# A change to a kernel

A Trainium2 kernel in Tile. Each change is traced through the code before it is run; then its result is given, and at the end why.

## The inputs

From the reference program:

~~~python
D_MODEL = 2048
BATCH = 1
SEQ = 256
DEPTH = 1
GRID_W = 64
WIN_H = 8
WIN_W = 16
Q_BLOCK = 128
HEAD_DIM = 128
NA_WIDTH = D_MODEL // 2
NA_HEADS = NA_WIDTH // HEAD_DIM
SSM_WIDTH = D_MODEL // 4
SSM_CH = 16
SSM_GROUPS = SSM_WIDTH // SSM_CH
SSM_STATE = 64
MEM_WIDTH = D_MODEL // 4
MEM_HEADS = 4
MEM_HEAD_DIM = MEM_WIDTH // MEM_HEADS
N_MEM = 256
MIX_WIDTH = NA_WIDTH + SSM_WIDTH + MEM_WIDTH
IN_WIDTH = 3 * NA_WIDTH + SSM_WIDTH + MEM_WIDTH
D_FF = 4 * D_MODEL
EPS = 1e-6
DT_MIN = 1e-3
DT_MAX = 1e-1
LAM_RE_MAX = -1e-4
kernel_name = "hybrid_natten_s5_memory_block"
_first_inputs = setup_inputs
_narrow_inputs = setup_inputs
~~~

The reference program's inputs, by name, type and shape:

~~~text
x: float32 [1, 256, 2048]
mem: float32 [1, 256, 2048]
norm_mix_pre: float32 [1, 2048]
w_in: float32 [1, 2048, 4096]
na_rpb: float32 [1, 8, 15, 31]
ssm_lam_re: float32 [1, 2, 32, 64]
ssm_lam_im: float32 [1, 2, 32, 64]
ssm_log_dt: float32 [1, 2, 32]
ssm_b_re: float32 [1, 2, 32, 64, 16]
ssm_b_im: float32 [1, 2, 32, 64, 16]
ssm_c_re: float32 [1, 2, 32, 16, 64]
ssm_c_im: float32 [1, 2, 32, 16, 64]
ssm_d: float32 [1, 32, 16]
w_glu: float32 [1, 512, 512]
b_glu: float32 [1, 512]
mem_norm: float32 [1, 2048]
w_mem_kv: float32 [1, 2048, 1024]
out_norm_na: float32 [1, 1024]
out_norm_ssm: float32 [1, 512]
out_norm_mem: float32 [1, 512]
w_out: float32 [1, 2048, 2048]
norm_mix_post: float32 [1, 2048]
norm_mlp_pre: float32 [1, 2048]
w_ff1: float32 [1, 2048, 8192]
w_ff2: float32 [1, 8192, 2048]
norm_mlp_post: float32 [1, 2048]
~~~

## The kernel

This version passes the check below. Parts that the changes do not touch are left out, as marked.

~~~python
import math
from contextlib import ExitStack
import numpy as np
import concourse.bass as bass
import concourse.tile as tile
from concourse import mybir
from concourse._compat import with_exitstack
from concourse.masks import make_identity
F32 = mybir.dt.float32
F32R = mybir.dt.float32r
I32 = mybir.dt.int32
AF = mybir.ActivationFunctionType
ALU = mybir.AluOpType
AX = mybir.AxisListType
PSUM = bass.MemoryType.PSUM
S = 256
D = 2048
KT = D // 128
DFF = 4 * D
GRID_W = 64
WIN_H = 8
WIN_W = 16
NAH = 8
MEMH = 4
EPS = 1e-6
LAM_RE_MAX = -1e-4
NB = S // 4
LEV = 6
SCALE = 128 ** -0.5
MASKED = -3.0e38
CH = 8
G1 = 6
HALF = DFF // 2 // 128
LASTK = 12
MARGIN = 200.0
MARGIN1 = 1200.0
SH_V = 1e9
SH_G = 500.0
BACK_V, BACK_G, BACK_A, BACK_TREE = 2600.0, 4000.0, 3000.0, 1700.0
WARM0, WARM1 = 7, 10
SUM_LAG = 5000.0
LAM_BACK = 900.0
GLU_AT = 2
V_PRE, V_MEM, V_NA, V_SSM, V_MO, V_POST, V_MLP, V_BGLU, V_D, NV = 0, 16, 32, 40, 44, 48, 64, 80, 84, 88
def plan():
    p = []
    def k_outer(m, cols, rows=KT):
        for k in range(rows):
            p.extend((m, k, c) for c in cols)
    def out_outer(m, cols, ks):
        for c in cols:
            p.extend((m, k, c) for k in ks)
# ... lines 53 to 61 left out
    for ks in (range(12, 16), range(8), range(8, 12)):
        for o in range(4):
            if o == GLU_AT and len(ks) == 8:
                out_outer("w_glu", range(4), range(4))
            for k in ks:
# ... lines 67 to 79 left out
def stream(mats):
    p = plan()
    out = np.empty((len(p) // CH, 128, CH, 128), np.float32)
    flat = {n: w.reshape(w.shape[0] // 128, 128, w.shape[1] // 128, 128) for n, w in mats.items()}
    for i, (m, k, c) in enumerate(p):
        out[i // CH, :, i % CH, :] = flat[m][k, :, c, :]
    return out.reshape(len(p) // CH, 128, CH * 128)
@with_exitstack
def hybrid_kernel(ctx: ExitStack, tc: tile.TileContext, A: dict, out: bass.AP, dbg=None):
    nc = tc.nc
    ctx.enter_context(tc.manual_schedule())
    mult, add, sub = ALU.mult, ALU.add, ALU.subtract
    clk = dict(V=0.0, G=0.0, A=0.0, E=0.0)
    chain = [None, 0.0]
    def book(e, cost):
        t = max(clk[e], clk["E"])
        if chain[0] is not None and chain[0] != e:
            t = max(t, chain[1])
        clk[e] = t + cost
        if chain[0] is not None:
            chain[:] = [e, t + cost + MARGIN]
    class Engine:
        def __init__(self, e, raw):
            self.e, self.raw = e, raw
        def __getattr__(self, name):
            f = getattr(self.raw, name)
            e = self.e
            def call(o, *a, **kw):
# ... lines 108 to 110 left out
                if e == "E":
# ... lines 112 to 116 left out
                    else:
                        c = max(n, 128) * 1.69 * (0.31 if m == 32 else 1.0) if n > 4 else 110.0
                elif name == "tensor_reduce":
                    c = 80 + 1.04 * a[0].shape[1] * a[0].shape[2]
                elif e == "A":
                    c = (205 + 0.83 * n + (80 if isinstance(kw.get("scale"), bass.AP) or "bias" in kw else 0)
                         + (186 if "accum_out" in kw else 0))
                elif e == "V":
                    c = (72 if n > 64 else 140) + n * {"tensor_copy": 0.52, "reciprocal": 8.0, "tensor_tensor_scan": 1.04,
                                   "tensor_scalar": 0.76, "memset": 0.3}.get(name, 1.04)
                else:
                    c = 155 + n * {"tensor_scalar": 0.9, "memset": 0.0, "tensor_copy": 1.6}.get(name, 2.1)
                if e == "V" and n > 64 and name == "tensor_tensor" and any(
                        abs(x.ap[-1][0]) >= 4 for x in (o, a[0]) if x.ap[-1][1] > 1):
                    c += 0.9 * n
# ... lines 132 to 134 left out
    V, G, ACT, PE = (Engine(e, r) for e, r in zip("VGAE", (nc.vector, nc.gpsimd, nc.scalar, nc.tensor)))
    const = ctx.enter_context(tc.tile_pool(name="const", bufs=1))
    wpool = ctx.enter_context(tc.tile_pool(name="wpool", bufs=3))
    small = ctx.enter_context(tc.tile_pool(name="small", bufs=4))
    ps = ctx.enter_context(tc.tile_pool(name="ps", bufs=1, space=PSUM))
    def acc():
        return ps.tile([128, 512], F32, name="acc", tag="bank", bufs=6)
    def att():
        return ps.tile([128, 512], F32, name="att", tag="bank", bufs=6)
    def big():
        return ps.tile([128, 1024], F32, name="big", tag="big", bufs=1)
    def tt(eng, o, a, b, op):
        eng.tensor_tensor(o, a, b, op=op)
    def stt(o, a, s, b, op0, op1):
        V.scalar_tensor_tensor(o, a, s, b, op0=op0, op1=op1)
    def ts(o, a, s1, op0, s2=None, op1=None, eng=None):
        if op1 is None:
            (eng or V).tensor_scalar(o, a, s1, None, op0=op0)
        else:
            (eng or V).tensor_scalar(o, a, s1, s2, op0=op0, op1=op1)
    def act(o, i, f=AF.Copy, **kw):
        ACT.activation(o, i, f, **kw)
    def split_task(h, l, src, g):
        act(h, src, AF.Copy, scale=g)
        yield
        stt(l, src, g, h.bitcast(F32), mult, sub)
    def split(h, l, src, g):
        act(h, src, AF.Copy, scale=g)
        stt(l, src, g, h.bitcast(F32), mult, sub)
    BD2 = const.tile([128, 2, 6, 128], F32, name="BD2")
    V.memset(BD2.rearrange("p a b c -> p (a b c)"), 0.0)
    BD = BD2[:, 0]
    vecs = const.tile([128, NV], F32, name="vecs")
    nc.scalar.dma_start(vecs, A["vecs"])
    dummy = small.tile([128, 2], F32, name="dummy", bufs=1)
    act(dummy, BD[:, 0, 0:2], AF.Exp)
    lam = const.tile([128, 3, 32], F32, name="lam")
    nc.scalar.dma_start(lam, A["lam"])
    def keep_warm(p, n):
        for _ in range(n):
            PE.matmul(p[:, 0:128], BD[:, 0, :], BD[:, 1, :], start=True, stop=True, skip_group_check=True)
    keep_warm(acc(), WARM0)
    ident = const.tile([128, 128], F32, name="ident")
    make_identity(nc, ident)
    ones = const.tile([128, 2], F32, name="ones")
    G.memset(ones, 1.0)
    mhalf = const.tile([128, 2], F32, name="mhalf")
    G.memset(mhalf, -0.5)
    pmask = const.tile([128, 2], F32, name="pmask")
    V.tensor_reduce(pmask, ident.rearrange("p (a j c) -> p j a c", a=4, j=2), axis=AX.XY, op=add)
    def col(base, i=0):
        return vecs[:, base + i:base + i + 1]
    tasks = []
    BACK = dict(V=BACK_V, G=BACK_G, A=BACK_A, v=BACK_TREE)
    def spawn(gen, pri=1, uses="VA", after=None):
        i = sum(1 for t in tasks if t[0] <= pri)
        tasks.insert(i, [pri, gen, clk[after] + MARGIN + MARGIN1 if after else clk["E"], uses])
        return gen
    def live(gen):
        return any(t[1] is gen for t in tasks)
    def step(t):
        chain[:] = ["", clk["E"]]
        try:
            more = next(t[1])
            t[2] = clk["E"] if more or not chain[0] else chain[1] + (MARGIN1 if t[0] <= 1 else 0.0)
        except StopIteration:
            tasks[:] = [u for u in tasks if u is not t]
            more = False
        chain[0] = None
        return more
    def tick():
        for t in list(tasks):
            more = t[2] <= clk["E"]
            while more and all(clk[e.upper()] - clk["E"] < BACK[e] for e in t[3]):
                more = step(t)
    def drain(g):
        while live(g):
            me = next(t for t in tasks if t[1] is g)
            was = dict(clk)
            clk["E"] = max(clk["E"], me[2])
            step(me)
            if clk == was:
                for t in list(tasks):
                    if t is not me:
                        step(t)
                if clk == was:
                    clk["E"] += 500.0
    def after(ns):
        t = clk["E"] + ns
        while clk["E"] < t:
            yield
    def wait_for(g):
        while live(g):
            yield
    def done(e):
        t = clk[e] + MARGIN
        while clk["E"] < t:
            yield
    wsrc = A["w"]
    NCHUNK = wsrc.shape[0]
    AHEAD, PREF = 2, 3
# ... lines 236 to 246 left out
    def cuts(c):
        return [0, 256, 512, CH * 128] if c == 0 else [0, CH * 128]
    def w_dma(upto):
        while W.nd <= min(upto, NCHUNK - 1):
            c = W.nd
            for f in before_dma.pop(c, ()):
                f()
            W.raw[c] = wpool.tile([128, CH * 128], F32, name="wraw", tag="wraw", bufs=3)
            for a, b in zip(cuts(c), cuts(c)[1:]):
                nc.sync.dma_start(W.raw[c][:, a:b], wsrc[c][:, a:b])
            W.nd += 1
    def conv_high(c):
        w_dma(c)
        for f in before_conv.pop(c, ()):
            f()
        keep = LASTK // 2 if c >= NCHUNK - LASTK // 2 else 0
        W.con[c] = tuple((hold[0] if keep else wpool).tile([128, CH * 128], F32R, name=n, tag=n, bufs=keep or 3)
                         for n in ("wh", "wl"))
        if c:
            act(W.con[c][0], W.raw[c])
    def conv_low(c):
        h, l = W.con[c]
        r = W.raw.pop(c)
        for a, b in zip(cuts(c), cuts(c)[1:]):
            if c == 0:
                act(h[:, a:b], r[:, a:b])
            tt(V, l[:, a:b], r[:, a:b], h[:, a:b].bitcast(F32), sub)
        W.end[c] = max(clk["A"], clk["V"])
        w_dma(c + PREF)
    def w_conv(upto):
        while W.nv <= min(upto, NCHUNK - 1):
            conv_high(W.nv)
            conv_low(W.nv)
            W.nv += 1
# ... lines 281 to 296 left out
    def mm3(o, wh, wl, xh, xl, start, stop):
        PE.matmul(o, wh, xh, start=start, stop=False, skip_group_check=True)
        PE.matmul(o, wh, xl, start=False, stop=False, skip_group_check=True)
        PE.matmul(o, wl, xh, start=False, stop=stop, skip_group_check=True)
    def mm_tok(o, fh, fl, wh, wl, start, stop):
        PE.matmul(o, fh, wh, start=start, stop=False, skip_group_check=True)
        PE.matmul(o, fh, wl, start=False, stop=False, skip_group_check=True)
        PE.matmul(o, fl, wh, start=False, stop=stop, skip_group_check=True)
    def rms(srcs, inv, name, bank=att, bcast=True, root=None, copy=True):
        v = small.tile([128, 2], F32, name="rv", tag="rv")
# ... lines 307 to 316 left out
        r = const.tile([128, 2], F32, name="rs_" + name)
# ... lines 318 to 329 left out
        b = const.tile([128, 256], F32, name="rb_" + name, tag="rb", bufs=3)
# ... lines 331 to 333 left out
    def run(g):
        while True:
            try:
                next(g)
            except StopIteration as e:
                return e.value
    def rsqrt(r, v):
        h = small.tile([128, 2], I32, name="rh", tag="rh")
        y = small.tile([128, 2], F32, name="ry", tag="ry")
        t = small.tile([128, 2], F32, name="rt", tag="rt")
        ts(h, v.bitcast(I32), 1, ALU.logical_shift_right)
        ts(y.bitcast(I32), h, -1.0, mult, 1597463007.0, add)
        ts(v, v, 0.5, mult)
        for i in range(3):
            tt(V, t, y, y, mult)
            stt(t, t, 1.0 if i < 2 else -1.0, v, mult, mult)
            stt(r if i == 2 else y, t, -1.5 if i < 2 else 1.5, y, add, mult)
    def rsqrt_pool(r, v):
        n = v.shape[1]
        y = small.tile([128, 2], F32, name="ry", tag="ry")[:, 0:n]
        t = small.tile([128, 2], F32, name="rt", tag="rt")[:, 0:n]
        tt(G, y, v, mhalf[:, 0:n], ALU.pow)
        tt(V, t, y, y, mult)
        stt(t, t, -0.5, v, mult, mult)
        stt(r, t, 1.5, y, add, mult)
    A1 = ExitStack()
    A2 = ExitStack()
    a1 = A1.enter_context(tc.tile_pool(name="a1", bufs=1, side="left"))
    a2 = A2.enter_context(tc.tile_pool(name="a2", bufs=1, side="right"))
    xH = a1.tile([128, KT, 256], F32R, name="xH", tag="x16", bufs=2)
    xL = a1.tile([128, KT, 256], F32R, name="xL", tag="x16", bufs=2)
    xst, mst = {}, {}
    sums = {}
    def x_in(k0, k1):
        q = k0 // 8
        if q not in xst:
            xst[q] = a2.tile([128, 8, 256], F32, name="xst", tag="AB", bufs=2)
        nc.sync.dma_start(xst[q][:, k0 - 8 * q:k1 - 8 * q, :], A["xT"][:, k0:k1, :])
    def m_in(q):
        mst[q] = a1.tile([128, 4, 256], F32, name="mst", tag="xst", bufs=2)
        nc.sync.dma_start(mst[q], A["memT"][:, 4 * q:4 * q + 4, :])
    def sumsq(name, src, eng=None, **kw):
        if name not in sums:
            sums[name] = a1.tile([128, 256], F32, name="sum_" + name, tag="sums", bufs=2)
            act(sums[name], src, AF.Square, **kw)
            return
        q = a1.tile([128, 256], F32, name="sq", tag="sq", bufs=2)
        act(q, src, AF.Square, **kw)
        tt(G, sums[name], sums[name], q, add)
    def x_prep(k):
        src = xst[k // 8][:, k % 8, :]
        split(xH[:, k, :], xL[:, k, :], src, col(V_PRE, k))
    tokst, part = {}, {}
    TOK = D // 2
    def tok_in(name, i):
        tokst[name, i] = a1.tile([128, TOK], F32, name="tokst", tag="v", bufs=2)
        t, h = i // 2, i % 2
        nc.sync.dma_start(tokst[name, i], A[name][:, t, h * TOK:(h + 1) * TOK])
    def tok_sum(name, i):
        if name not in part:
            part[name] = small.tile([128, 2, 2], F32, name="part_" + name, bufs=1)
        t, h = i // 2, i % 2
        q = tokst.pop((name, i))
        act(q, q, AF.Square, accum_out=part[name][:, t, h:h + 1])
    memS = {}
    def m_prep(k):
        src = mst[k // 4][:, k % 4, :]
        m = a1.tile([128, 2, 256], F32R, name="memS", tag="asb", bufs=4)
        memS[k] = m
        split(m[:, 0, :], m[:, 1, :], src, col(V_MEM, k))
    def at(table, c, f, *a):
        table.setdefault(c, []).append(lambda: f(*a))
# ... lines 406 to 420 left out
    def t32(name):
        return const.tile([128, 32], F32, name=name)
    lr, th, lbr, lbi, cfr, cfi = (t32(n) for n in ("lr", "th", "lbr", "lbi", "cfr", "cfi"))
    pw = a2.tile([128, LEV, 3, 32], F32, name="pw")
    def s32(name):
        return small.tile([128, 32], F32, name=name, tag=name, bufs=1)
    def gs(eng, o, a, s1, op0, s2=None, op1=None):
        if s2 is None and eng is G:
            s2, op1 = 0.0, add
        lam_ops[eng.e].append(lambda: ts(o, a, s1, op0, s2, op1, eng=eng))
    def gt(eng, o, a, b, op):
        lam_ops[eng.e].append(lambda: tt(eng, o, a, b, op))
    def gst(eng, o, a, c, b, op0, op1):
        if eng is V:
            lam_ops["V"].append(lambda: stt(o, a, c, b, op0, op1))
        else:
            u = s32("u")
            gs(G, u, a, c, op0)
            gt(G, o, u, b, op1)
    def horner(eng, p, x, cs):
        gs(eng, p, x, cs[0], mult)
        for c in cs[1:]:
            gst(eng, p, p, c, x, add, mult)
    def nearest(eng, k, x, f):
        gs(eng, k, x, f, mult, 12582912.0, add)
        gs(eng, k, k, -12582912.0, add)
    def minus(eng, r, x, k, parts):
        for i, c in enumerate(parts):
            gst(eng, r, k, -c, x if i == 0 else r, mult, add)
    def exp32(o, x):
        t, n, r = s32("et"), s32("ek"), s32("er")
        ni = small.tile([128, 32], I32, name="eni", tag="eni", bufs=1)
        gs(V, o, x, 88.0, ALU.min, -87.0, ALU.max)
        nearest(V, n, o, 1.4426950408889634)
        minus(V, r, o, n, (0.693359375, -2.12194440054690583e-4))
        gs(V, ni, n, 127.0, add, 8388608.0, mult)
        horner(V, t, r, [1.0 / math.factorial(i) for i in range(7, 0, -1)])
        gst(V, o, t, 1.0, ni.bitcast(F32), add, mult)
    lam_ops = dict(V=[], G=[])
    def lam_list():
        LR, LI, LD = lam[:, 0, :], lam[:, 1, :], lam[:, 2, :]
# ... lines 462 to 521 left out
    def lam_task(e):
        if e == "V":
            lam_list()
        else:
            yield from until(lambda: den_done)
        for f in lam_ops[e]:
            f()
            while clk[e] > clk["E"] + LAM_BACK:
                yield
    W0, CC, XS = {}, {}, {}
    def bcd(x, u0, n, k):
        return x[:, 8 * u0:8 * (u0 + n)][:, None, :, None].to_broadcast([128, 2, 8 * n, k])
    uT = a2.tile([128, 4, 256], F32, name="uT")
    U4 = a2.tile([128, 16, NB], F32, name="U4")
    wx = a2.tile([128, 8, 4, 2, 16], F32, name="wx")
    V.memset(wx.rearrange("p n l j b -> p (n l j b)"), 0.0)
    loaded = {}
    def load_b(ut):
        W0[ut] = a2.tile([128, 2, 2, 4, 2, 16], F32, name="W0", tag="W0", bufs=2)
        raw = W0[ut].rearrange("p d c q j b -> p (d c q j b)")[:, 0:256]
        nc.sync.dma_start(raw, A["b"][:, ut])
        loaded[ut] = raw, clk["E"] + 6000.0
    def prep_b(ut):
        yield from until(lambda: ut in loaded and clk["E"] > loaded[ut][1])
        raw = loaded[ut][0]
        w = a2.tile([128, 2, 2, 4, 4, 16], F32, name="W", tag="W", bufs=1)
        par = a2.tile([128, 4, 2, 2, 4], F32, name="par", tag="par", bufs=1)
        for i, x in enumerate((cfr, cfi, lbr, lbi)):
            act(par[:, i], x[:, 8 * ut:8 * ut + 8].rearrange("p (d q) -> p d q", d=2)[:, :, None, :]
                .to_broadcast([128, 2, 2, 4]))
        yield from done("A")
        for l in range(4):
            o = w[:, :, :, :, l, :]
            src = (w[:, :, :, :, l - 1, :].rearrange("p d c q b -> p (d c q) b") if l
                   else raw.rearrange("p (n b) -> p n b", b=16))
            r_, i_ = (par[:, 2 * min(l, 1) + i].rearrange("p d c q -> p (d c q)")[:, :, None].to_broadcast([128, 16, 16])
                      for i in range(2))
            t = a2.tile([128, 2, 2, 4, 16], F32, name="pt", tag="pt", bufs=1)
            tt(V, t.rearrange("p d c q b -> p (d c q) b"), src, i_, mult)
            tt(V, o.rearrange("p d c q b -> p (d c q) b"), src, r_, mult)
            tt(V, o[:, :, 0], o[:, :, 0], t[:, :, 1], sub)
            tt(V, o[:, :, 1], o[:, :, 1], t[:, :, 0], add)
            yield True
        yield from done("V")
        act(W0[ut].rearrange("p d c q j b -> p (d c q) j b"),
            w[:, :, :, :, 0, :].rearrange("p d c q b -> p (d c q) b")[:, :, None, :].to_broadcast([128, 16, 2, 16]))
        w0_done.add(ut)
        if ut % 2 == 0:
            XS[ut // 2] = a2.tile([128, 2, 16, NB], F32, name="XS", tag="AB", bufs=2)
        for d in range(2):
            for j in range(2):
                h = slice(64 * j, 64 * j + 64)
                act(wx[h, :, ::-1 if d == 0 else 1, j, :], w[h, d].rearrange("p c q l b -> p (c q) l b"))
            yield
            wt = a2.tile([128, 2, 4, 128], F32, name="W1T", tag="W1T", bufs=2)
            for c in range(2):
                p = att()
                for q in range(4):
                    PE.transpose(p[:, q * 128:(q + 1) * 128], wx[:, 4 * c + q].rearrange("p l j b -> p (l j b)"), ident)
                act(wt[:, c].rearrange("p q m -> p (q m)"), p)
            spawn(incr(ut, d, wt, clk["A"] + MARGIN), 2, "A")
            yield
        yield from until(lambda: (ut, 1) in xs_part)
    def incr(ut, d, wt, t0):
        yield from until(lambda: ssm_done and clk["E"] > t0 and (d == 0 or (ut, 0) in xs_part))
        p = att()
        X = p.rearrange("p (c q m) -> p c q m", c=2, q=4)
        for c in range(2):
            for q in range(4):
                PE.matmul(X[:, c, q, :], wt[:, c, q, :], U4[:, 4 * ut + q, :], start=True, stop=True,
                          skip_group_check=True)
        c0 = 8 * (ut % 2) + 4 * d
        act(XS[ut // 2][:, :, c0:c0 + 4, ::-1 if d else 1], X)
        xs_part.add((ut, d))
        yield
    CCs = [a2.tile([128, 64, 32], F32, name="CC", tag=f"CC{i}") for i in range(2)]
    for t in CCs:
        G.memset(t.rearrange("p n b -> p (n b)"), 0.0)
    def prep_c(ut):
        cw = a2.tile([128, 4, 2, 8, 16], F32, name="Cw", tag="ps" if ut < 2 else "W", bufs=1)
# ... lines 602 to 605 left out
        for l in range(1, 4):
            C, L = cw[:, l - 1], cw[:, l]
            t = a2.tile([128, 2, 8, 16], F32, name="pt", tag="pt", bufs=1)
            tt(V, t, C, bcd(lbi, ut, 1, 16), mult)
            tt(V, L, C, bcd(lbr, ut, 1, 16), mult)
            tt(V, L[:, 0], L[:, 0], t[:, 1], add)
            tt(V, L[:, 1], L[:, 1], t[:, 0], sub)
            yield True
        yield from done("V")
        for j in range(2):
            h = slice(64 * j, 64 * j + 64)
            act(CCs[ut % 2][h, :, 16 * j:16 * j + 16], cw[h].rearrange("p l c q b -> p (l c q) b"))
        CC[ut] = CCs[ut % 2].rearrange("p (l c q) b -> p l c q b", l=4, c=2)
        yield
    def k0(ut):
        p = att()
        cc = CC[ut]
        for d in range(2):
            for q in range(4):
                for c in range(2):
                    PE.matmul(p[32 * q:32 * q + 32, 96 * d:96 * d + 96],
                              W0[ut][:, d, c, q].rearrange("p j b -> p (j b)"),
                              cc[:, 0:3, c, 4 * d + q, :], start=(c == 0), stop=(c == 1), skip_group_check=True,
                              tile_position=(0, 32 * q))
        BD = BD2[:, ut % 2]
        for q in range(4):
            r = slice(32 * q, 32 * q + 32)
            for j in range(2):
                act(BD[r, 0:6, 32 * q + 16 * j:32 * q + 16 * j + 16],
# ... lines 635 to 637 left out
    def tree(g):
        X = XS[g]
        cols = slice(16 * g, 16 * g + 16)
        for up, l in [(1, l) for l in range(LEV)] + [(0, l) for l in range(LEV - 2, -1, -1)]:
            h = 1 << l
            d0 = 2 * h - 1 if up else 3 * h - 1
            n = len(range(d0, NB, 2 * h))
            dst, src = X[:, :, :, d0::2 * h], X[:, :, :, d0 - h:NB - h:2 * h]
            t = a2.tile([128, 2, 16, NB // 2], F32, name="ps", tag="ps", bufs=1)[:, :, :, 0:n]
            tt(V, t, src[:, ::-1], pw[:, l, 0:2, cols][:, :, :, None].to_broadcast([128, 2, 16, n]), mult)
            yield True
            tt(V, dst, dst, t, add)
            yield True
            tt(V, t, src, pw[:, l, 2, cols][:, None, :, None].to_broadcast([128, 2, 16, n]), mult)
            yield True
            tt(V, dst, dst, t, add)
            yield True
        yield from done("V")
    yg = uT
    yHL = {}
    def ssm_out(ut):
        p = att()
        BD = BD2[:, ut % 2]
        for n, (m, i, k, o) in enumerate(((0, 0, 3, 0), (3, 1, 3, 1), (1, 0, 2, 1), (4, 2, 2, 1), (2, 0, 1, 2),
                                          (5, 3, 1, 1))):
            PE.matmul(p[:, o * NB:(o + k) * NB], BD[:, m, :], uT[:, ut, i * NB:(i + k) * NB], start=(n == 0),
                      stop=False, skip_group_check=True)
        H = XS[ut // 2]
        for i in range(4):
            for d in range(2):
                l = (i + 1) % 4 if d == 0 else (4 - i) % 4
                for c in range(2):
                    for q in range(4):
                        h = H[:, c, 8 * (ut % 2) + 4 * d + q, :]
                        if d == 0:
                            o0, h = (1, h[:, 0:NB - 1]) if l else (0, h)
                        else:
                            o0, h = (0, h[:, NB - 2::-1]) if l else (0, h[:, ::-1])
                        n = NB - 1 if l else NB
                        PE.matmul(p[32 * q:32 * q + 32, i * NB + o0:i * NB + o0 + n], CC[ut][:, l, c, 4 * d + q, :],
                                  h, start=False, stop=(i == 3 and d == 1 and c == 1), skip_group_check=True,
                                  tile_position=(0, 32 * q))
        y = yg[:, ut, :]
        t = a2.tile([128, 256], F32, name="gt", tag="gt", bufs=1)
        stt(y, y, col(V_D, ut), p[:, 0:256], mult, add)
        out_done.add(ut)
        yield
        act(t, y, AF.Square)
        yield
        ts(t, t, 0.044715, mult, 1.0, add, eng=G)
        tt(G, t, t, y, mult)
        yield
        act(t, t, AF.Tanh, scale=math.sqrt(2.0 / math.pi))
        yield
        stt(yg[:, ut, :], t, 1.0, y, add, mult)
        if dbg:
            dbg(f"y{ut}", y)
        yield
    ssm_done = []
    prepc, k0s, trees, out_done, w0_done, xs_part = (set() for _ in range(6))
    lam_done, pw_done, den_done = [], [], []
    def until(f):
        while not f():
            yield
    def b_task():
        yield from until(lambda: lam_done)
        for ut in range(4):
            yield from prep_b(ut)
    def c_task():
        yield from until(lambda: lam_done)
        for ut in range(4):
            yield from until(lambda: ut < 2 or ut - 2 in out_done and (3, 1) in xs_part)
            yield from prep_c(ut)
            prepc.add(ut)
    def tree_task():
        for g in range(2):
            yield from until(lambda: pw_done and (2 * g + 1, 1) in xs_part and len(prepc) >= 2)
            yield from tree(g)
            trees.add(g)
    def k0_task():
        for ut in range(4):
            yield from until(lambda: ut in prepc and ut in w0_done and (ut < 2 or ut - 2 in out_done))
            yield from k0(ut)
            k0s.add(ut)
            if ut < 2:
                load_b(ut + 2)
    def ssm_task():
        for ut in range(4):
            yield from until(lambda: ut // 2 in trees and ut in k0s)
            yield from ssm_out(ut)
        yield from ssm_fin()
    def ssm_fin():
        yHL["H"] = a2.tile([128, 4, 256], F32R, name="yH", tag="AB", bufs=2)
        yHL["L"] = a2.tile([128, 4, 256], F32R, name="yL", tag="AB", bufs=2)
        half = const.tile([128, 1], F32, name="half")
        V.memset(half, 0.5)
        for ut in range(4):
            yield from split_task(yHL["H"][:, ut, :], yHL["L"][:, ut, :], yg[:, ut, :], half)
    def att_task(qk, vt, bias, hl, name, gcol):
        q, k = qk[:, 0, :], qk[:, 1, :]
        p = att()
        for t in range(2):
            PE.matmul(p[:, t * 256:(t + 1) * 256], q[:, t * 128:(t + 1) * 128], k, start=True, stop=True,
                      skip_group_check=True)
        P = a1.tile([128, 2, 256], F32, name="P", tag="asb", bufs=4)
        Pf = P.rearrange("p a b -> p (a b)")
        if bias is None:
            ts(Pf, p, -SCALE, mult)
        else:
            stt(Pf, p, -SCALE, bias.rearrange("p a b -> p (a b)"), mult, sub)
        mn = small.tile([128, 2], F32, name="mn", tag="mn")
        sm = small.tile([128, 2], F32, name="sm", tag="sm")
        V.tensor_reduce(mn, P, axis=AX.X, op=ALU.min)
        for t in range(2):
            act(P[:, t, :], P[:, t, :], AF.Exp, bias=mn[:, t:t + 1], scale=-1.0, accum_out=sm[:, t:t + 1])
        yield
        V.reciprocal(sm, sm)
        yield
        for t in range(2):
            act(P[:, t, :], P[:, t, :], AF.Copy, scale=sm[:, t:t + 1])
        yield
        p = att()
        for kt in range(2):
            for t in range(2):
                PE.transpose(p[:, kt * 256 + t * 128:kt * 256 + (t + 1) * 128], P[:, t, kt * 128:(kt + 1) * 128],
                             ident)
        PT = a1.tile([128, 2, 256], F32, name="PT", tag="asb", bufs=4)
        act(PT.rearrange("p a b -> p (a b)"), p)
        yield
        p = att()
        for kt in range(2):
            PE.matmul(p[:, 0:256], vt[:, kt, :], PT[:, kt, :], start=(kt == 0), stop=(kt == 1),
                      skip_group_check=True)
        if gcol is None:
            act(hl, p[:, 0:256])
        else:
            act(hl[0], p[:, 0:256], AF.Copy, scale=gcol)
        sumsq(name, p[:, 0:256])
        yield
        if gcol is not None:
            stt(hl[1], p[:, 0:256], gcol, hl[0].bitcast(F32), mult, sub)
            yield
    for ut in range(2):
        at(before_dma, 5 + ut, load_b, ut)
    spawn(lam_task("V"), 2, "V")
# ... lines 783 to 788 left out
    def rx_task():
        st_rx["t"], st_rx["b"] = yield from rms(part["xt"], 1.0 / D, "x")
    pu = big()
    pq = [att(), att()]
    def g0out(o):
        return pu[:, o * 256:(o + 1) * 256] if o < 4 else pq[(o - 4) // 2][:, (o % 2) * 256:(o % 2) * 256 + 256]
    for k in range(KT):
        if k == 13:
            rx = spawn(rx_task(), pri=1)
        for o in range(8):
            wh, wl = take(1)
            mm3(g0out(o), wh, wl, xH[:, k, :], xL[:, k, :], start=(k == 0 and o % 2 == 0), stop=(k == KT - 1))
    qkm = a1.tile([128, MEMH, 2, 256], F32, name="qkm")
    drain(rx)
    def g0_evac():
        b = st_rx["b"]
        tt(V, uT, pu.rearrange("p (a b) -> p a b", a=4), b[:, None, :].to_broadcast([128, 4, 256]), mult)
        for j in range(2):
            tt(V, qkm[:, 2 * j:2 * j + 2, 0, :], pq[j].rearrange("p (a b) -> p a b", a=2),
               b[:, None, :].to_broadcast([128, 2, 256]), mult)
        yield
        for q in range(4):
            for i in range(4):
                o = U4[32 * i:32 * i + 32, q:16:4, :]
                s = uT[32 * q:32 * q + 32, :, i * NB:(i + 1) * NB]
                act(o, s)
            if q == 1:
                yield
        ssm_done.append(1)
        if dbg:
            dbg("uT", uT.rearrange("p a b -> p (a b)"))
        yield
    ge = spawn(g0_evac(), pri=1)
    def rm_task():
        st_rx["mt"], st_rx["mb"] = yield from rms(part["mt"], 1.0 / D, "m")
    pk = [acc(), acc()]
    pv = [acc(), acc()]
    def mem_k(k):
        for o in range(4):
            wh, wl = take(1)
            m = memS[k]
            mm3(pk[o // 2][:, (o % 2) * 256:(o % 2) * 256 + 256], wh, wl, m[:, 0, :], m[:, 1, :],
                start=(k == 0 and o % 2 == 0), stop=(k == KT - 1))
    def mem_v(k):
        wh, wl = take(4)
        m = memS[k]
        for t in range(2):
            s = slice(t * 128, (t + 1) * 128)
            mm_tok(pv[t], m[:, 0, s], m[:, 1, s], wh, wl, start=(k == 0), stop=(k == KT - 1))
    for k in range(KT):
# ... lines 839 to 849 left out
    mixm = a1.tile([128, 2, MEMH, 256], F32R, name="mixm", tag="mix")
    yna = a1.tile([128, NAH, 256], F32, name="yna")
    rsX, rbX = st_rx["t"], st_rx["b"]
    memt = []
    vm = a1.tile([128, 2, 512], F32, name="v", tag="v", bufs=2)
    for j in range(2):
        tt(V, qkm[:, 2 * j:2 * j + 2, 1, :], pk[j].rearrange("p (a b) -> p a b", a=2),
           st_rx["mb"][:, None, :].to_broadcast([128, 2, 256]), mult)
    for t in range(2):
        act(vm[:, t, :], pv[t], AF.Copy, scale=st_rx["mt"][:, t:t + 1])
    def mem_task():
        for h in range(MEMH):
            yield from att_task(qkm[:, h], vm[:, :, h * 128:(h + 1) * 128], None, (mixm[:, 0, h, :], mixm[:, 1, h, :]),
                                "mo", col(V_MO, h))
        yield from after(SUM_LAG)
        st_rx["mo"], _ = yield from rms([sums["mo"]], 1.0 / 512, "mo", bcast=False)
    mt = spawn(mem_task(), pri=1, after="V")
    naT = []
    biasT = {}
    def load_bias(h):
        biasT[h] = a1.tile([128, 2, 256], F32, name="bias", tag="xst", bufs=2)
        nc.sync.dma_start(biasT[h], A["bias"][h])
    for g in range(2):
        pv2 = [acc(), acc()]
        for k in range(KT):
            wh, wl = take(4)
            for t in range(2):
                s = slice(t * 128, (t + 1) * 128)
                mm_tok(pv2[t], xH[:, k, s], xL[:, k, s], wh, wl, start=(k == 0), stop=(k == KT - 1))
        vt = a1.tile([128, 2, 512], F32, name="v", tag="v", bufs=2)
        for t in range(2):
            act(vt[:, t, :], pv2[t], AF.Copy, scale=rsX[:, t:t + 1])
        for h in range(4 * g, 4 * g + 4):
            load_bias(h)
# ... lines 884 to 889 left out
            qk = a1.tile([128, 2, 256], F32, name="qk", tag="qk", bufs=2)
            tt(V, qk, pp.rearrange("p (a b) -> p a b", a=2), rbX[:, None, :].to_broadcast([128, 2, 256]), mult)
            hh = h % 4
            naT.append(spawn(att_task(qk, vt[:, :, hh * 128:(hh + 1) * 128], biasT[h], yna[:, h, :], "na", None),
                             pri=1, after="V"))
    drain(mt)
    acc1 = a1.tile([128, 2, D], F32, name="acc1", tag="x16", bufs=2)
    mixn = a1.tile([128, 2, NAH, 256], F32R, name="mixn", tag="x16", bufs=2)
    def na_fin():
        for h in range(NAH):
            yield from wait_for(naT[h])
            yield from split_task(mixn[:, 0, h, :], mixn[:, 1, h, :], yna[:, h, :], col(V_NA, h))
    def na_rms():
        yield from wait_for(nf)
        yield from after(SUM_LAG)
        st_rx["na"], _ = yield from rms([sums["na"]], 1.0 / 1024, "na", bcast=False)
    nf = spawn(na_fin(), pri=1)
    nr = spawn(na_rms(), pri=1)
    def out_group(mh, ml, n):
        po = [acc(), acc()]
        for k in range(n):
            wh, wl = take(4)
            for t in range(2):
                s = slice(t * 128, (t + 1) * 128)
                mm_tok(po[t], mh[:, k, s], ml[:, k, s], wh, wl, start=(k == 0), stop=(k == n - 1))
        return po
    def quarter(o):
        return slice(o * 512, (o + 1) * 512)
    for o in range(4):
        po = out_group(mixm[:, 0], mixm[:, 1], 4)
# ... lines 920 to 923 left out
    def glu():
# ... lines 925 to 931 left out
        def fin():
            hb = const.tile([128, 4], F32, name="hb")
            ts(hb, vecs[:, V_BGLU:V_BGLU + 4], 0.5, mult)
            g4 = const.tile([128, 4], F32, name="g4")
            ts(g4, vecs[:, V_SSM:V_SSM + 4], 0.25, mult)
            m = a1.tile([128, 2, 4, 256], F32R, name="mixs", tag="mix")
            mixs["H"], mixs["L"] = m[:, 0], m[:, 1]
            for o in range(4):
                t = a2.tile([128, 256], F32, name="gt", tag="gt", bufs=1)
                act(t, pz[o // 2][:, (o % 2) * 256:(o % 2) * 256 + 256], AF.Tanh, bias=hb[:, o:o + 1], scale=0.5)
                stt(yg[:, o, :], t, 1.0, yg[:, o, :], add, mult)
                sumsq("s", yg[:, o, :], scale=0.25)
                split(mixs["H"][:, o, :], mixs["L"][:, o, :], yg[:, o, :], g4[:, o:o + 1])
                yield True
            yield
            st_rx["s"], _ = yield from rms([sums["s"]], 1.0 / 512, "s", bcast=False)
            if dbg:
                dbg("ys", yg.rearrange("p a b -> p (a b)"))
        return spawn(fin(), pri=0)
    def post1(o, po):
        yield from wait_for(nr)
        for t in range(2):
            a = acc1[:, t, quarter(o)]
            stt(a, po[t], st_rx["na"][:, t:t + 1], a, mult, add)
        yield
    gl = None
    for o in range(4):
# ... lines 959 to 961 left out
        if o == 2:
            drain(nr)
        p1 = spawn(post1(o, out_group(mixn[:, 0], mixn[:, 1], NAH)), 1)
    drain(p1)
    drain(gl)
    A2.close()
    X1 = ExitStack()
    x1 = X1.enter_context(tc.tile_pool(name="xp", bufs=1, side="right")).tile([128, 2, D], F32, name="x1")
    def load_x1(o, t):
        nc.sync.dma_start(x1[:, t, quarter(o)], A["xt"][:, t, quarter(o)])
# ... lines 972 to 977 left out
    s1 = small.tile([128, 2, 4], F32, name="s1", bufs=1)
    gpost = {}
    def load_post(o):
        gpost[o] = a1.tile([128, 512], F32, name="gpost", tag="xst", bufs=2)
        nc.sync.dma_start(gpost[o], A["post"][:, quarter(o)].to_broadcast([128, 512]))
    for o in range(2):
        load_post(o)
    r1, v1 = (small.tile([128, 2], F32, name=n, bufs=1) for n in ("r1", "v1"))
    def evac2(t, c, p):
        a = acc1[:, t, c]
        stt(a, p, st_rx["s"][:, t:t + 1], a, mult, add)
    def square2(t, c, total):
        a = acc1[:, t, c]
        q = a1.tile([128, 512], F32, name="sq2", tag="asb", bufs=4)[:, c.start % 512:(c.stop - 1) % 512 + 1]
        act(q, a, AF.Square, accum_out=total)
    def post2(o, po):
        for t in range(2):
            evac2(t, quarter(o), po[t])
        yield
        for t in range(2):
            square2(t, quarter(o), s1[:, t, o:o + 1])
            a = acc1[:, t, quarter(o)]
            tt(G, a, a, gpost[o], mult)
        if o < 2:
            load_post(o + 2)
        yield
# ... lines 1004 to 1009 left out
    sx = small.tile([128, 1], F32, name="sx", bufs=1)
# ... lines 1011 to 1027 left out
    V.tensor_reduce(v1, s1, axis=AX.X, op=add)
# ... lines 1029 to 1031 left out
    B = ExitStack()
    bp = B.enter_context(tc.tile_pool(name="bp", bufs=1, side="right"))
    hs = bp.tile([128, KT, 2, 256], F32R, name="hs")
    hT = {}
    def x1_part(c):
        for t in range(2):
            if c.stop <= 256:
                stt(x1[:, t, c], acc1[:, t, c], r1[:, t:t + 1], x1[:, t, c], mult, add)
            else:
                if c.start >= 1536:
                    stt(acc1[:, t, c], acc1[:, t, c], r1[:, t:t + 1], gpost[3][:, c.start - 1536:c.stop - 1536], mult, mult)
                else:
                    act(acc1[:, t, c], acc1[:, t, c], AF.Copy, scale=r1[:, t:t + 1])
                tt(G, x1[:, t, c], x1[:, t, c], acc1[:, t, c], add)
    def h_turn(k):
        p = att()
        for t in range(2):
            PE.transpose(p[:, t * 128:(t + 1) * 128], x1[:, t, k * 128:(k + 1) * 128], ident)
        hT[k] = p
    def h_high(k):
        act(hs[:, k, 0, :], hT[k][:, 0:256], AF.Copy, scale=col(V_MLP, k))
    def h_low(k):
        stt(hs[:, k, 1, :], hT[k][:, 0:256], col(V_MLP, k), hs[:, k, 0, :].bitcast(F32), mult, sub)
    def h_prep(k):
        h_turn(k)
        h_high(k)
        h_low(k)
    def ff1(p, wh, wl, k, start, stop):
        PE.matmul(p[:, 0:512], wh, hs[:, k].rearrange("p a b -> p (a b)"), start=start, stop=False,
                  skip_group_check=True)
        PE.matmul(p[:, 256:512], wl, hs[:, k, 0, :], start=False, stop=stop, skip_group_check=True)
# ... lines 1063 to 1079 left out
    for k in range(KT):
# ... lines 1081 to 1083 left out
        for o in range(G1):
            wh, wl = take(1)
            if k == 0:
                PE.matmul(pg[o][:, 0:256], wh, hs[:, k, 0, :], start=True, stop=False, skip_group_check=True)
                low.append((wh, wl))
            else:
                ff1(pg[o], wh, wl, k, False, k == KT - 1)
        for i in range(2):
            for o, w in enumerate(low):
                PE.matmul(pg[o][:, 256:512], w[1 - i], hs[:, k, i, :], start=False, stop=False, skip_group_check=True)
        if k == 0:
            h_prep(2)
        if k < 6:
            x1_part(slice(256 * k + 512, 256 * k + 768))
    A1.close()
    C = ExitStack()
    cp = C.enter_context(tc.tile_pool(name="cp", bufs=1, side="left"))
    fH = cp.tile([128, HALF, 256], F32R, name="fH", tag="fH")
    fL = cp.tile([128, HALF, 256], F32R, name="fL", tag="fL")
    facc = cp.tile([128, 2, D], F32, name="facc")
    g3t = {}
    def load_g3(o):
        g3t[o] = cp.tile([128, 512], F32, name="g3", tag="g3", bufs=2)
        nc.sync.dma_start(g3t[o], A["g3"][:, o * 512:(o + 1) * 512].to_broadcast([128, 512]))
    fs = small.tile([128, 2, 4], F32, name="fs", bufs=1)
    def f_evac(p, o):
        r, f = (cp.tile([128, 512], F32, name=n, tag=n, bufs=2)[:, 0:256] for n in ("fr", "ff"))
        act(r, p[:, 0:256])
        tt(V, r, r, p[:, 256:512], add)
        stt(f, r, 0.0, r, ALU.max, mult)
        yield
        act(fH[:, o, :], f)
        tt(V, fL[:, o, :], f, fH[:, o, :].bitcast(F32), sub)
    def g1_evac():
        for o in range(G1):
            yield from f_evac(pg[o], o)
            yield
    s3 = small.tile([128, 2, 4], F32, name="s3", bufs=1)
    def x1_task():
        for o in range(4):
            for t in range(2):
                q = cp.tile([128, 512], F32, name="ff", tag="ff", bufs=2)
                act(q, x1[:, t, quarter(o)], AF.Square, accum_out=s3[:, t, o:o + 1])
            yield
        V.tensor_reduce(vb, s3, axis=AX.X, op=add)
        ts(vb, vb, 1.0 / D, mult, EPS, add)
        rsqrt_pool(rt, vb)
    rt, r22, r24, vb, v, y, tn, r = (small.tile([128, 2], F32, name=n, bufs=1)
                                 for n in ("rt2", "r22", "r24", "vb", "fv", "fy", "ft", "fr2"))
    def fin_pre():
        load_g3(3)
        tt(V, r22, rt, rt, mult)
        stt(r24, r22, 1.0 / D, r22, mult, mult)
        V.tensor_reduce(vb, fs[:, :, 0:3], axis=AX.X, op=add)
        tt(V, vb, vb, r24, mult)
        ts(vb, vb, EPS, add)
    def fin(t, p):
        s = slice(t, t + 1)
        f, q = (cp.tile([128, 512], F32, name=n, tag=n, bufs=2) for n in ("fr", "ff"))
        act(q, p, AF.Square, accum_out=fs[:, t, 3:4])
        stt(v[:, s], fs[:, t, 3:4], r24[:, s], vb[:, s], mult, add)
        tt(V, f, p, g3t[3], mult)
        tt(G, y[:, s], v[:, s], mhalf[:, s], ALU.pow)
        tt(V, tn[:, s], y[:, s], y[:, s], mult)
        stt(tn[:, s], tn[:, s], -0.5, v[:, s], mult, mult)
        tt(G, y[:, s], y[:, s], r22[:, s], mult)
        stt(r[:, s], tn[:, s], 1.5, y[:, s], add, mult)
        for o in range(4):
            c = slice(o * 512, (o + 1) * 512)
            stt(facc[:, t, c], facc[:, t, c] if o < 3 else f, r[:, s], x1[:, t, c], mult, add)
            nc.sync.dma_start(out[t, :, c], facc[:, t, c])
    fe = []
    ge = spawn(g1_evac(), 2)
    for half in range(2):
        o0 = G1 if half == 0 else 0
        for o in range(o0, HALF):
            if half == 0 and o == o0 + 10:
                drain(ge)
            if len(fe) > 1:
# ... lines 1163 to 1171 left out
        else:
            drain(xt)
            B.close()
            E = ExitStack()
            hold.append(E.enter_context(tc.tile_pool(name="hp", bufs=1, side="right")))
        for o in range(4):
# ... lines 1178 to 1187 left out
            for k in range(HALF):
                wh, wl = take(4)
                for t in range(2):
                    if t == 1 and half == 1 and o == 3 and k >= HALF - LASTK:
                        held[k] = wh, wl
                        continue
                    s = slice(t * 128, (t + 1) * 128)
                    mm_tok(po[t], fH[:, k, s], fL[:, k, s], wh, wl, start=(s0 and k == 0), stop=(s1 and k == HALF - 1))
            c = slice(o * 512, (o + 1) * 512)
            if half == 1 and o < 3:
                load_g3(o)
            if held:
# ... lines 1200 to 1203 left out
            if o < 3:
                for t in range(2):
                    if half == 0:
                        act(facc[:, t, c], po[t])
                    else:
                        tt(V, facc[:, t, c], po[t], facc[:, t, c], add)
                        q = cp.tile([128, 512], F32, name="ff", tag="ff", bufs=2)
                        act(q, facc[:, t, c], AF.Square, accum_out=fs[:, t, o:o + 1])
                        tt(G, facc[:, t, c], facc[:, t, c], g3t[o][:, :], mult)
        if half == 0:
            fH = cp.tile([128, HALF, 256], F32R, name="fH", tag="fH")
            fL = cp.tile([128, HALF, 256], F32R, name="fL", tag="fL")
    E.close()
    X1.close()
    C.close()
PERM = np.concatenate([np.arange(i, S, 4) for i in range(4)])
def arrange(inputs):
    I = {k: np.asarray(v) for k, v in inputs.items()}
    f = lambda n: I[n][0]
    def fmajor(a):
        return np.ascontiguousarray(a.T.reshape(KT, 128, a.shape[0]).transpose(1, 0, 2))
    def cols(v):
        return v.reshape(-1, 128).T
    A = {}
    A["w"] = stream({n: f(n) for n in ("w_in", "w_mem_kv", "w_glu", "w_out", "w_ff1", "w_ff2")})
    A["xT"] = fmajor(I["x"][0][PERM])
    A["memT"] = fmajor(I["mem"][0])
    A["vecs"] = np.ascontiguousarray(np.concatenate(
        [cols(f(n)) for n in ("norm_mix_pre", "mem_norm", "out_norm_na", "out_norm_ssm", "out_norm_mem",
                              "norm_mix_post", "norm_mlp_pre", "b_glu")] + [cols(f("ssm_d").reshape(-1))], axis=1))
    A["xt"] = np.ascontiguousarray(I["x"][0][PERM].reshape(2, 128, D).transpose(1, 0, 2))
    A["mt"] = np.ascontiguousarray(I["mem"][0].reshape(2, 128, D).transpose(1, 0, 2))
    A["post"] = np.ascontiguousarray(f("norm_mix_post").reshape(1, D))
    A["g3"] = np.ascontiguousarray(f("norm_mlp_post").reshape(1, D))
    def per_state(v):
        return v.reshape(2, 4, 4, 2, 64).transpose(3, 4, 1, 0, 2).reshape(128, 32)
    ldt = np.broadcast_to(f("ssm_log_dt")[:, :, None], (2, 32, 64))
    A["lam"] = np.ascontiguousarray(np.stack([per_state(f("ssm_lam_re")), per_state(f("ssm_lam_im")), per_state(ldt)],
                                             axis=1))
    def blocks(re, im, axis):
        return np.stack([a.reshape(2, 4, 4, 2, 64, 16).transpose(3, 4, 1, 0, 2, 5).reshape(128, 4, 2, 4, 16)
                         for a in (re, im)], axis=axis)
    A["b"] = np.ascontiguousarray(blocks(f("ssm_b_re"), f("ssm_b_im"), 3).reshape(128, 4, 256))
    c = blocks(f("ssm_c_re").transpose(0, 1, 3, 2), f("ssm_c_im").transpose(0, 1, 3, 2), 2).reshape(128, 4, 2, 8, 16)
    A["c"] = np.ascontiguousarray(c)
    rows = S // GRID_W
    kh, kw = min(WIN_H, rows), WIN_W
    t = np.arange(S)
    r, c = t // GRID_W, t % GRID_W
    r0, c0 = np.clip(r - kh // 2, 0, rows - kh), np.clip(c - kw // 2, 0, GRID_W - kw)
    inside = ((r[None] >= r0[:, None]) & (r[None] < r0[:, None] + kh)
              & (c[None] >= c0[:, None]) & (c[None] < c0[:, None] + kw))
    dr = np.clip(r[None] - r[:, None] + WIN_H - 1, 0, 2 * WIN_H - 2)
    dc = np.clip(c[None] - c[:, None] + WIN_W - 1, 0, 2 * WIN_W - 2)
    b = np.where(inside[None], f("na_rpb")[:, dr, dc], np.float32(MASKED))
    b = b[:, PERM][:, :, PERM].reshape(NAH, 2, 128, S).transpose(0, 2, 1, 3)
    A["bias"] = np.ascontiguousarray(b.astype(np.float32, copy=False))
    return A
def kernel(**inputs):
    import concourse.bacc as bacc
    from concourse.bass_utils import run_bass_kernel_spmd
    arrays = {f"in_{k}_dram": v for k, v in arrange(inputs).items()}
    nc = bacc.Bacc("TRN2", target_bir_lowering=False, num_devices=1)
    A = {k[3:-5]: nc.dram_tensor(k, v.shape, mybir.dt.from_np(v.dtype), kind="ExternalInput").ap()
         for k, v in arrays.items()}
    out = nc.dram_tensor("out_0_dram", (2, 128, D), F32, kind="ExternalOutput").ap()
    with tile.TileContext(nc) as tc:
        hybrid_kernel(tc, A, out)
    r = run_bass_kernel_spmd(nc, [arrays], core_ids=[0])
    y = np.asarray(r.results[0]["out_0_dram"])
    return np.ascontiguousarray(y.reshape(4, NB, D).transpose(1, 0, 2)).reshape(1, S, D)
~~~

## The check

Each version is built for the chip and then run in the instruction-level simulator with its race detector on. The run must end, and the outputs must be finite and agree with the reference within bounds. A version can fail by a data race, a semaphore race, a deadlock, NaN or inf, wrong values, a read of memory that it has not written, or a refusal by the build. The simulator fills memory that was never written with NaN and refuses most reads of bytes that still belong to an earlier tile. Tile gives a tile its slot at its first write; tiles of one tag take their slots in the order in which the code first writes them, while other ready work may be reordered; a deadlock over slots is found when the kernel is built.

## Change 1, to the kernel above

~~~diff
--- before.py
+++ after.py
@@ -28,6 +28,7 @@
 LEV = 6
 SCALE = 128 ** -0.5
 MASKED = -3.0e38
+WIN_K = 160
 CH = 8
 G1 = 6
 HALF = DFF // 2 // 128
@@ -653,7 +654,7 @@
             tt(V, dst, dst, t, add)
             yield True
         yield from done("V")
-    yg = uT
+    yg = U4.rearrange("p (u q) n -> p u (q n)", u=4)
     yHL = {}
     def ssm_out(ut):
         p = att()
@@ -677,7 +678,7 @@
                         PE.matmul(p[32 * q:32 * q + 32, i * NB + o0:i * NB + o0 + n], CC[ut][:, l, c, 4 * d + q, :],
                                   h, start=False, stop=(i == 3 and d == 1 and c == 1), skip_group_check=True,
                                   tile_position=(0, 32 * q))
-        y = yg[:, ut, :]
+        y = uT[:, ut, :]
         t = a2.tile([128, 256], F32, name="gt", tag="gt", bufs=1)
         stt(y, y, col(V_D, ut), p[:, 0:256], mult, add)
         out_done.add(ut)
@@ -689,7 +690,9 @@
         yield
         act(t, t, AF.Tanh, scale=math.sqrt(2.0 / math.pi))
         yield
-        stt(yg[:, ut, :], t, 1.0, y, add, mult)
+        yield from until(lambda: (3, 1) in xs_part)
+        stt(yg[:, ut, :].rearrange("p (c r) -> p r c", c=16), t.rearrange("p (r c) -> p r c", c=16), 1.0,
+            y.rearrange("p (r c) -> p r c", c=16), add, mult)
         if dbg:
             dbg(f"y{ut}", y)
         yield
@@ -736,15 +739,19 @@
     def att_task(qk, vt, bias, hl, name, gcol):
         q, k = qk[:, 0, :], qk[:, 1, :]
         p = att()
+        n = 256 if bias is None else WIN_K
+        P = a1.tile([128, 2, 256], F32, name="P", tag="asb", bufs=4)
+        if n < 256:
+            G.memset(P[:, 0, n:256], 0.0)
         for t in range(2):
-            PE.matmul(p[:, t * 256:(t + 1) * 256], q[:, t * 128:(t + 1) * 128], k, start=True, stop=True,
-                      skip_group_check=True)
-        P = a1.tile([128, 2, 256], F32, name="P", tag="asb", bufs=4)
+            PE.matmul(p[:, t * 256:t * 256 + n], q[:, t * 128:(t + 1) * 128], k[:, t * (256 - n):t * (256 - n) + n],
+                      start=True, stop=True, skip_group_check=True)
+        if bias is None:
+            ts(P.rearrange("p a b -> p (a b)"), p, -SCALE, mult)
+        else:
+            stt(P[:, :, 0:n], p.rearrange("p (a b) -> p a b", a=2)[:, :, 0:n], -SCALE, bias, mult, sub)
         Pf = P.rearrange("p a b -> p (a b)")
-        if bias is None:
-            ts(Pf, p, -SCALE, mult)
-        else:
-            stt(Pf, p, -SCALE, bias.rearrange("p a b -> p (a b)"), mult, sub)
+        P = P[:, :, 0:n]
         mn = small.tile([128, 2], F32, name="mn", tag="mn")
         sm = small.tile([128, 2], F32, name="sm", tag="sm")
         V.tensor_reduce(mn, P, axis=AX.X, op=ALU.min)
@@ -759,15 +766,16 @@
         p = att()
         for kt in range(2):
             for t in range(2):
-                PE.transpose(p[:, kt * 256 + t * 128:kt * 256 + (t + 1) * 128], P[:, t, kt * 128:(kt + 1) * 128],
-                             ident)
+                o, k0 = kt * n + t * 128, t * n + kt * 128
+                PE.transpose(p[:, o:o + 128], Pf[:, k0:k0 + 128], ident)
         PT = a1.tile([128, 2, 256], F32, name="PT", tag="asb", bufs=4)
-        act(PT.rearrange("p a b -> p (a b)"), p)
+        PT = PT[:, :, 0:n]
+        act(PT, p.rearrange("p (a b) -> p a b", a=2)[:, :, 0:n])
         yield
         p = att()
         for kt in range(2):
-            PE.matmul(p[:, 0:256], vt[:, kt, :], PT[:, kt, :], start=(kt == 0), stop=(kt == 1),
-                      skip_group_check=True)
+            PE.matmul(p[:, kt * (256 - n):kt * (256 - n) + n], vt[:, kt, :], PT[:, kt, :], start=(kt == 0),
+                      stop=(kt == 1), skip_group_check=True)
         if gcol is None:
             act(hl, p[:, 0:256])
         else:
@@ -802,10 +810,14 @@
     drain(rx)
     def g0_evac():
         b = st_rx["b"]
-        tt(V, uT, pu.rearrange("p (a b) -> p a b", a=4), b[:, None, :].to_broadcast([128, 4, 256]), mult)
         for j in range(2):
             tt(V, qkm[:, 2 * j:2 * j + 2, 0, :], pq[j].rearrange("p (a b) -> p a b", a=2),
                b[:, None, :].to_broadcast([128, 2, 256]), mult)
+        yield
+        for u in range(4):
+            tt(V, uT[:, u].rearrange("p (r c) -> p c r", c=16),
+               pu[:, u * 256:(u + 1) * 256].rearrange("p (c r) -> p c r", c=16), b.rearrange("p (c r) -> p c r", c=16),
+               mult)
         yield
         for q in range(4):
             for i in range(4):
@@ -867,7 +879,7 @@
     naT = []
     biasT = {}
     def load_bias(h):
-        biasT[h] = a1.tile([128, 2, 256], F32, name="bias", tag="xst", bufs=2)
+        biasT[h] = a1.tile([128, 2, WIN_K], F32, name="bias", tag="xst", bufs=2)
         nc.sync.dma_start(biasT[h], A["bias"][h])
     for g in range(2):
         pv2 = [acc(), acc()]
@@ -1216,7 +1228,8 @@
     E.close()
     X1.close()
     C.close()
-PERM = np.concatenate([np.arange(i, S, 4) for i in range(4)])
+PERM = np.arange(S).reshape(4, 16, 4).transpose(1, 2, 0).reshape(S)
+assert GRID_W == 64
 def arrange(inputs):
     I = {k: np.asarray(v) for k, v in inputs.items()}
     f = lambda n: I[n][0]
@@ -1256,7 +1269,10 @@
     dr = np.clip(r[None] - r[:, None] + WIN_H - 1, 0, 2 * WIN_H - 2)
     dc = np.clip(c[None] - c[:, None] + WIN_W - 1, 0, 2 * WIN_W - 2)
     b = np.where(inside[None], f("na_rpb")[:, dr, dc], np.float32(MASKED))
-    b = b[:, PERM][:, :, PERM].reshape(NAH, 2, 128, S).transpose(0, 2, 1, 3)
+    b = b[:, PERM][:, :, PERM]
+    outside = ~inside[PERM][:, PERM]
+    assert outside[:128, WIN_K:].all() and outside[128:, :S - WIN_K].all()
+    b = np.stack([b[:, :128, :WIN_K], b[:, 128:, S - WIN_K:]], axis=2)
     A["bias"] = np.ascontiguousarray(b.astype(np.float32, copy=False))
     return A
 def kernel(**inputs):
@@ -1271,4 +1287,6 @@
         hybrid_kernel(tc, A, out)
     r = run_bass_kernel_spmd(nc, [arrays], core_ids=[0])
     y = np.asarray(r.results[0]["out_0_dram"])
-    return np.ascontiguousarray(y.reshape(4, NB, D).transpose(1, 0, 2)).reshape(1, S, D)
+    out = np.empty((1, S, D), np.float32)
+    out[0, PERM] = y.reshape(S, D)
+    return out
~~~

### Trace

1. The hunks, in order.
- `WIN_K = 160`: new constant.
- `yg` now aliases `U4` (a2, [128,16,64]) in place of `uT`.
- `ssm_out`: `y = uT[:, ut, :]`; the last `stt` waits on `(3, 1) in xs_part` and writes `yg` through a `(c r)` view.
- `att_task`: `n` is 256 or 160. `P` (tag `asb`) gets `G.memset(P[:, 0, n:256])`. The score matmuls, `stt` and softmax shrink to `n` columns.
- Transposes: `o = kt*n + t*128` in PSUM `p`, `k0 = t*n + kt*128` in `Pf`. The `PT` copy and the value matmuls use `n` columns.
- `g0_evac`: `uT` is written per `u` through an `(r c)` view, after `qkm` and a new `yield`.
- `load_bias`: tile [128,2,160], tag `xst`.
- Host: new `PERM`, two asserts, cropped bias, output scatter.

2. `PERM`. Token t = 64·row + 4·cq + cr. The transpose gives position = 16·cq + 4·cr + row, so position = 4·column + row. Queries 0:128 have columns 0 to 31, so `c0` ≤ 23, keys have column ≤ 38 and position < 156 ≤ 160. Queries 128:256 have columns 32 to 63, so `c0` ≥ 24 and position ≥ 96 = `S - WIN_K`. Both asserts hold. The stack has shape [8,128,2,160], matching the tile. `out[0, PERM] = y` inverts the order.

3. Does `uT` keep its old order? The old order was j = 64·(t mod 4) + t//4 = 64·cr + 16·row + cq. The input view `(c r)` with `c=16` gives c = cq and r = 4·cr + row. The output view `(r c)` writes j = 16·r + c = 64·cr + 16·row + cq, which equals the old order. `b` uses the same view as `pu`. Each `tt` has one PSUM input and one SBUF input. The `U4` copies and `ssm_done.append(1)` still follow in the same generator.

4. `yg` on `U4`. The last `stt` writes position 16·c + r from j = 16·r + c, the inverse of step 3. `incr(ut, d)` reads `U4[:, 4*ut+q, :]`, which is the range `yg[:, ut, :]`. `incr(3, 1)` waits on `(3, 0)`, and each `prep_b` ends with `until((ut, 1) in xs_part)`, so `(3, 1)` implies that all eight `incr` were traced. Their progress depends on `load_b(2)` and `load_b(3)`, issued after `k0(0)` and `k0(1)`, and not on the end of `ssm_out`. So the wait can be met, and `out_done.add(ut)` comes before it. The single `gt` slot is held longer, and its next users are the next `ssm_out` and `fin`.

5. Score phase with n = 160. For t=0 the matmul writes `p[0:160]` from keys 0:160. For t=1 it writes `p[256:416]` from keys 96:256. The `stt` reads `p` as [2,256] cut to 0:160, which is those two ranges. It writes `P[:, :, 0:160]` of a tile whose t-stride is 256. In flat `Pf` columns, block 0 lies at 0:160, the memset zeros at 160:256 and block 1 at 256:416. Columns 416:512 are never written. The memset runs on GpSimd into SBUF, which is legal.

6. The four transposes with n = 160.
- kt=0, t=0: reads `Pf[0:128]`, writes `p[0:128]`.
- kt=0, t=1: reads `Pf[160:288]`, writes `p[128:256]`.
- kt=1, t=0: reads `Pf[128:256]`, writes `p[160:288]`.
- kt=1, t=1: reads `Pf[288:416]`, writes `p[288:416]`.

Do these reads touch unwritten bytes? The highest column is 415 and 160:256 holds zeros, so they do not. Do they pick the right keys? For kt=0, t=1 the read is 96 zeros for keys 0 to 95, then `Pf[256:288]`, which is block 1's keys 96 to 127. For kt=1, t=0 it is keys 128 to 159, then 96 zeros. For kt=1, t=1 it is keys 128 to 255. The read side is consistent.

7. The write side of the same transposes. The second writes `p[128:256]`, and the third then writes `p[160:288]` over part of it. The Trainium skill, "PSUM — Partial Sum Buffer", states that matmuls start and complete in program order, so the third lands last on 160:256. The surviving `p[128:160]` holds queries 128 to 159 against keys 0 to 127. Are the lost queries needed? Query 160 has column 40, `c0` = 32 and keys from position 128 on, so queries 160 to 255 have no weight on keys below 128. The overwrite removes only masked weights, which suits a packed layout of stride n: kt=0 at `p[0:160]` for queries 0:160, and kt=1 at `p[160:320]`. The value matmul for kt=1 writes `p[:, 96:256]`, so it expects queries 96 to 255. The packed range `p[160:320]` holds queries 0 to 127 followed by 128 to 159, which does not fit. Queries 96 to 255 sit at `p[256:416]`: 256:288 are queries 96 to 127 from the third transpose, and 288:416 are queries 128 to 255 from the fourth.

8. The copy `act(PT, p.rearrange("p (a b) -> p a b", a=2)[:, :, 0:n])` has stride 256, not n. It reads `p[0:160]` and `p[256:416]`. This corrects the packed reading of step 7: the first range is queries 0:160 for kt=0 and the second is queries 96:256 for kt=1, exactly what step 7 located. Both ranges are written by the transposes. The dropped queries 0 to 95 have column ≤ 23, `c0` ≤ 15 and keys below position 124, so they have no weight on keys from 128 on. Query 96 has column 24 and keys up to position 127. Nothing needed is lost. The overlap 160:256 is never read, so it does not matter whether it adds or overwrites.

9. Value matmuls. kt=0 with `start=True` writes `p[0:160]`, and kt=1 with `start=False` writes `p[96:256]`. The Trainium skill, "PSUM — Partial Sum Buffer", states that a first matmul clears the written-bits over the whole bank in the 32-partition quadrants that it writes, and that a later one adds where the bit is set and overwrites where it is clear. So 96:160 accumulates and 160:256 is overwritten, which is the wanted sum. `ssm_out` also follows a narrower `start=True` write with wider ones, but the stated rule is what closes this. All of `p[0:256]` is written before `act(hl, ...)` and `sumsq`.

10. n = 256. Here `o = kt*256 + t*128` and `k0 = t*256 + kt*128`, the old indices. The value matmuls target `p[:, 0:256]` twice, and no memset is issued.

11. Slots and waits. The first write of `P` is now the memset, traced in the same step as the `stt` that used to be first, so the order within `asb` is unchanged. It waits on GpSimd for a slot whose previous readers were traced earlier. A `sumsq` add queued behind it is only delayed. The extra `yield` in `g0_evac` releases `pq` one step before `pu`. The lines that drain `ge` and the body of `glu` are left out. The bias tile shrinks and nothing grows.

12. Weighing. Token order, windows and both aliases close. The riskiest new access is the `start=False` value matmul onto `p[96:256]`, of which 160:256 holds stale bytes. The `start=(kt == 0)` on the matmul before it clears those bits. Next comes the overlapped transpose range 160:256, which the stride-256 copy skips. The version should pass.

Verdict before the run: it passes the check (chance of passing: 80 in 100).

### Result

The version passed the check. It also gave the right result on a Trainium2 chip.

## Why change 1 passed

A near version failed with a data race:

~~~text
PsumBankConflict: PSUM bank conflict (core 0): PE WRITE(att_2211) and the earlier PE WRITE(att_2211) both use PSUM bank 4, partitions 0-31, and nothing orders them: the earlier instruction is PE instruction #1117 and engine PE is only synchronized with PE instructions through #1069. PSUM collision: two Tensor Engine matmuls from different row tiles (stationary operands at SBUF partitions 0 and 96, tiling mode 32x128) write the same PSUM bank quadrant (partitions 0-127 and 0-127) without ordering. The PE array runs different row tiles of one tiling mode concurrently; on trn2 this is NRT error 1004 (PSUM_COLLISION) at 4 or more fp32 columns per matmul and silently wrong sums at 1-2 columns.
[cut]
~~~

From that version to this one:

~~~diff
--- before.py
+++ after.py
@@ -767,17 +767,14 @@
         for kt in range(2):
             for t in range(2):
-                a, b = max(t * 128, kt * (256 - n)), min(t * 128 + 128, kt * (256 - n) + n)
-                k0 = t * n + kt * 128
-                o = kt * n + a - kt * (256 - n)
-                r = slice(a - t * 128, b - t * 128)
-                PE.transpose(p[:, o:o + b - a], Pf[r, k0:k0 + 128], ident[r, r])
+                o, k0 = kt * n + t * 128, t * n + kt * 128
+                PE.transpose(p[:, o:o + 128], Pf[:, k0:k0 + 128], ident)
         PT = a1.tile([128, 2, 256], F32, name="PT", tag="asb", bufs=4)
-        act(PT.rearrange("p a b -> p (a b)")[:, 0:2 * n], p[:, 0:2 * n])
+        PT = PT[:, :, 0:n]
+        act(PT, p.rearrange("p (a b) -> p a b", a=2)[:, :, 0:n])
         yield
         p = att()
         for kt in range(2):
-            PE.matmul(p[:, kt * (256 - n):kt * (256 - n) + n], vt[:, kt, :],
-                      PT.rearrange("p a b -> p (a b)")[:, kt * n:kt * n + n], start=(kt == 0), stop=(kt == 1),
-                      skip_group_check=True)
+            PE.matmul(p[:, kt * (256 - n):kt * (256 - n) + n], vt[:, kt, :], PT[:, kt, :], start=(kt == 0),
+                      stop=(kt == 1), skip_group_check=True)
         if gcol is None:
             act(hl, p[:, 0:256])
~~~

The weakest place is the four transposes in `att_task` with n = 160. All four write one PSUM tile, and the second (`p[128:256]`) and third (`p[160:288]`) overlap on 160:256. `PE.transpose(p[:, o:o + 128], Pf[:, k0:k0 + 128], ident)` keeps every operand on all 128 partitions, so there is one row tile. The stride-256 copy reads only `p[0:160]` and `p[256:416]`.

The near version cut the transposes to `Pf[r, ...]` with `ident[r, r]`. For kt=0, t=1, `r` is 0:32 and the output is `p[128:160]`. For kt=1, t=0, `r` is 96:128 and the output is `p[160:192]`. These match the message's partitions 0 and 96 in mode 32x128, so they are likely the pair in bank 4.

The rule: TensorE writes from different row tiles of one tiling mode into one bank and quadrant need explicit ordering, even at disjoint columns, and queue order does not give it. The message states this for one bank and quadrant; that the columns are disjoint is read off the two outputs above. The Trainium skill, "PSUM — Partial Sum Buffer", agrees, with error 1004 at 4 or more fp32 columns.

Full-height reads need `G.memset(P[:, 0, n:256], 0.0)`. Those zeros supply `p[128:160]` for keys 0 to 95 and `p[256:288]` for keys 160 to 255. Removing the memset was not run.

The trace in hindsight. The forecast was right. Step 8 decided it: the stride-256 copy reads `p[0:160]` and `p[256:416]` and skips the overlap. Step 8 says query 96 has "keys up to position 127". That is true: column 24 gives `c0` = 16 and columns 16 to 31, so the last position is 127. Step 9's aside on `ssm_out` is false: its `start=True` write covers `p[0:192]` and the next one `p[64:256]`, which reaches past the first but is no wider; the step's conclusion does not rest on it. Step 7 leaned on program order without noting that, in one tiling mode, it covers one bank and quadrant only within one row tile, which the full-height operands satisfy. Step 11 rested on the left-out drain of `ge` and the body of `glu`; the pass settles both for the simulator, and the chip run confirms the values.

To carry over. When transposes or matmuls that share one PSUM tile are narrowed to partition slices of their SBUF operands, compute each start partition. Different row tiles of one tiling mode writing one bank and quadrant without ordering collide even at disjoint columns, while full 128-partition operands over zeroed padding stay in one row tile.
